# A change to a kernel

A Trainium2 kernel in raw Bass. Each change is traced through the code before it is run; then its result is given, and at the end why.

## The inputs

From the reference program:

~~~python
D_MODEL = 1024
BATCH = 1
SEQ = 256
DEPTH = 2
CHUNK = 64
N_MIXERS = 2
N_CONV_LAYERS = (DEPTH + 1) // 2
N_MLA_LAYERS = DEPTH // 2
D_FF = 2816
FFN_RES_WEIGHT = 0.5
CONV_WIDTH = 31
N_HEADS = 8
QK_NOPE = 128
QK_ROPE = 64
V_HEAD = 128
Q_LORA = 512
KV_LORA = 256
ROPE_THETA = 10000.0
Q_BLOCK = 128
RMS_EPS = 1e-6
POS_OFFSET_MAX = 65536
DEPTH_2 = 1
GRID_W = 64
CTX_LEN = 256
HG_HEADS = 4
HG_DK = 128
HG_DV = 128
HG_KEY = HG_HEADS * HG_DK
HG_VAL = HG_HEADS * HG_DV
HG_CHUNK = 64
ATT_HEADS = 8
ATT_KV_HEADS = 2
ATT_HEAD_DIM = 64
ATT_GROUPS = ATT_HEADS // ATT_KV_HEADS
ATT_Q = ATT_HEADS * ATT_HEAD_DIM
ATT_KV = ATT_KV_HEADS * ATT_HEAD_DIM
ROPE_AXIS_DIM = ATT_HEAD_DIM // 2
N_EXPERTS = 16
EC_CAPACITY_FACTOR = 2
EXPERT_FF = 1024
IN_SPLITS = (HG_KEY, HG_KEY, HG_KEY, HG_VAL, HG_VAL, ATT_Q, ATT_KV, ATT_KV, D_MODEL, D_MODEL)
IN_COLS = 3 * HG_KEY + 2 * HG_VAL + ATT_Q + 2 * ATT_KV + 2 * D_MODEL
N_MOD = 6
NORM_EPS = 1e-6
_drawn_inputs = setup_inputs
def setup_inputs(seed=0):
    out = dict(first_inputs(seed))
    for name, value in second_inputs(seed + 1).items():
        if name != "x":
            out[name + "_2"] = value
    return out
def setup_inputs(seed=0):
    import zlib
    import numpy as np
    out = dict(_drawn_inputs(seed))
    spreads = {}
    factors = {'ffn_norm1': 4.048,
     'mix_norm': 3.57,
     'ffn_norm2': 4.658,
     'conv_norm': 3.602,
     'mla_q_norm': 8.0,
     'mla_kv_norm': 8.0,
     'ctx_2': 4.542,
     'b_mod_2': 3.941,
     'norm2_g_2': 3.02,
     'hg_norm_g_2': 4.694,
     'q_norm_g_2': 8.0,
     'k_norm_g_2': 8.0}
    for name, (base, spread) in spreads.items():
        noise = np.random.default_rng([zlib.crc32(name.encode()), seed]).standard_normal(out[name].shape)
        drawn = base * np.exp(spread * noise) if base else spread * noise
        out[name] = __import__('jax').numpy.asarray(drawn.astype(out[name].dtype))
    for name, factor in factors.items():
        out[name] = (out[name] * factor).astype(out[name].dtype)
    return out
~~~

## The kernel

This version passes the check below. Parts that the changes do not touch are left out, as marked.

~~~python
from contextlib import ExitStack
import numpy as np
import concourse.bass as bass
from concourse import mybir
F32 = mybir.dt.float32
F32R = mybir.dt.float32r
I32 = mybir.dt.int32
U8 = mybir.dt.uint8
BF16 = mybir.dt.bfloat16
ALU = mybir.AluOpType
ACT = mybir.ActivationFunctionType
AX_X = mybir.AxisListType.X
P = 128
D = 1024
KD = D // P
T = 256
TT = T // P
FF = 2816
EPS = 1e-6
SLOTS = 6
SLOT = 2048
FF_CHUNK = 256
FF_STEPS = FF // FF_CHUNK
CONV_W = 31
MLA_HEADS, NOPE, ROPE, VH = 8, 128, 64, 128
Q_LORA, KV_LORA = 512, 256
UKV_KEYS, UKV_VALUES, ROPE_BANK = 2, ((4, 0), (4, 7)), 5
KEEP_WARM = 4
BEGUN = 5
MLA_SCALE = (NOPE + ROPE) ** -0.5
MASKED = -1e30
CHUNK = 64
N_MOD = 6
HG_HEADS = 4
ATT_HEADS, ATT_HD, ATT_KV = 8, 64, 2
ATT_SCALE = ATT_HD ** -0.5
EXPERTS, CAP, EFF = 16, 32, 1024
LEVELS = [64, 32, 16, 8, 4, 2, 1]
ROUND_WIDE, ROUND_DIAG = len(LEVELS), len(LEVELS) + 1
ROUNDS = len(LEVELS) + 2
STREAM = [("ffn0", 33), ("pw1", 8), ("mod_conv", 12), ("pw2", 4), ("ffn1", 33), ("ffn2", 33),
          ("mod_mla", 2), ("mla_a", 4), ("mod_latent", 2), ("uq", 4), ("ukv", 2), ("mod_rope", 2), ("mla_o", 4),
          ("ffn3", 33), ("mod_final", 2), ("w_in", 25), ("branch", 4), ("w_out", 4), ("experts", 12 * EXPERTS)]
FIRST = {}
_at = 0
for _name, _n in STREAM:
    FIRST[_name] = _at
    _at += _n
FOUR_FROM = FIRST["mod_final"]
PLACE = [n % SLOTS if n < FOUR_FROM else (n - FOUR_FROM) % 4 for n in range(FIRST["experts"])]
PRIOR = [max([m for m in range(n) if PLACE[m] == PLACE[n]], default=None) for n in range(len(PLACE))]
LOADS = [PLACE[:n + 1].count(PLACE[n]) for n in range(len(PLACE))]
LAST_IN = [max(n for n in range(len(PLACE)) if PLACE[n] == p) for p in range(4)]
SPLIT = ("ffn0", "pw1", "pw2", "ffn1", "ffn2", "ffn3")
HALF_BUFS = 4
WARM_UP = 12
HALF = {}
for _name, _n in STREAM:
    if _name in SPLIT:
        for _s in range(_n):
            HALF[FIRST[_name] + _s] = 2 * len(HALF)
X_PIECES = {"ffn0": 4, "pw1": 4, "pw2": 4, "ffn1": 4, "ffn2": 4, "ffn3": 4}
X_BEFORE = {name: sum(list(X_PIECES.values())[:i]) for i, name in enumerate(X_PIECES)}
NORMS = ("ffn0", "conv_in", "conv_out", "context", "ffn1", "ffn2", "mla", "mla_q", "mla_kv", "ffn3", "tokens", "final1")
NORM = {name: i + 1 for i, name in enumerate(NORMS)}
# ... lines 66 to 72 stand in the diff
NORMED = ("mla_q", "mla_kv")
XN = {name: i + 1 for i, name in enumerate(NORMED)}
NORM_PIECES = {"conv_out": 0, "context": 4, "mla": 8, "tokens": 12}
SHIFTED = {"context": 0, "tokens": 4}
UPDATES = {0: 0, 1: 2, 2: 3, 3: 5}
MOD_CHUNKS, MOD_EARLY = 12, 6
MOD_SLOT = [FIRST["mod_conv"] + 2 * _c for _c in range(MOD_EARLY)] + \
           [FIRST["mod_mla"], FIRST["mod_latent"], FIRST["mod_rope"], FIRST["mod_final"],
            FIRST["w_in"] + 18, FIRST["w_in"] + 21]
def w_in_slot(s):
    return FIRST["w_in"] + s + (0 if s < 18 else 2 if s == 18 else 4)
ROWS_FIRST = 32
ROWS_A = {"ffn_norm1": 0, "mix_norm": 16, "ffn_norm2": 32, "conv_norm": 48, "mla_q_norm": 56, "mla_kv_norm": 60,
          "final_norm": 62}
N_ROWS_A = 70
ROWS_B = {"c_2": 0, "c_ctx_2": 8, "b_mod_2": 16, "norm1_g_2": 64, "norm2_g_2": 72, "hg_lb_logits_2": 80,
          "hg_norm_g_2": 96, "final_norm_g_2": 100}
N_ROWS_B = 108
CONST = {}
def constant_table():
    p = np.arange(P)
    parts = {
        "ident": np.eye(P),
        "ones": np.ones((P, T)),
        "headsum": (p[:, None] // ATT_HD == p[None, :] // ATT_HD),
    }
    quad = p[:, None] % 32 == np.arange(32)[None, :]
    def rotation(half):
        m = np.zeros((P, P))
        for col in range(P):
            if col % (2 * half) < half:
                m[col + half, col] = -1.0
            else:
                m[col - half, col] = 1.0
        return m
    parts["rope_rot"] = rotation(ROPE // 2)
    parts["axial_rot"] = rotation(ATT_HD // 4)
    rows = np.repeat(np.arange(T // 64, dtype=np.float32), 64)
    cols = np.tile(np.arange(64, dtype=np.float32), T // 64)
    axis_dim = ATT_HD // 2
    freq = (np.float64(10000.0) ** (-np.arange(0, axis_dim, 2) / axis_dim)).astype(np.float32)
    d = p % ATT_HD
    ang = np.where((d // axis_dim == 0)[:, None], rows[None, :], cols[None, :]).astype(np.float32)
    ang = (ang * freq[d % (axis_dim // 2)][:, None]).astype(np.float32)
    parts["axial_cos"] = np.cos(ang.astype(np.float64))
    parts["axial_sin"] = np.sin(ang.astype(np.float64))
    parts["iota"] = np.tile(np.arange(1, CAP + 1), (P, 1))
    parts["group_sum"] = (p[:, None] % 32 == np.arange(EXPERTS)[None, :])
    parts["cond_sel"] = (p[:, None] % 32 == np.arange(2)[None, :])
    parts["mask_rows"] = (p[:, None] == 0) & (p[None, :] < CHUNK)
# ... lines 123 to 142 left out
def build(nc, x, positions, ffn_norm1, ffn1_w1, ffn1_w3, ffn1_w2, mix_norm, ffn_norm2, ffn2_w1, ffn2_w3, ffn2_w2,
# ... lines 144 to 155 left out
    with ExitStack() as ctx:
# ... lines 157 to 159 left out
        def sem(name):
            if name not in sems:
                sems[name] = ctx.enter_context(nc.semaphore(name))
            return sems[name]
        ps = ctx.enter_context(nc.psum_tensor("banks", [P, 8, 512], F32))
# ... lines 165 to 171 left out
        squares = sb("squares", [P, KD, 2 * T])
# ... lines 173 to 177 left out
        vec_a = sb("vec_a", [P, N_ROWS_A])
        vec_b = sb("vec_b", [P, N_ROWS_B])
        qk_gain = sb("qk_gain", [P, 2])
        w_dw_room = sb("w_dw_room", [P, KD * 32])
        w_dw = w_dw_room[:, 0:2 * CONV_W].rearrange("p (k w) -> p k w", w=CONV_W)
# ... lines 183 to 190 left out
        small = sb("small", [P, 64])
# ... lines 192 to 194 left out
        neg_max, exp_sum, exp_rinv = small[:, 8:10], small[:, 10:12], small[:, 12:14]
        h_root, h_rinv = small[:, 24:26], small[:, 26:28]
        row_gain, eps_sq = small[:, 0:KD], small[:, 30:31]
        router_shift = small[:, 32:32 + EXPERTS]
        pair_gain = small[:, 48:64].rearrange("p (a k) -> p a k", a=2)
        route = std[:, 0:T]
        zero_w = sb("zero_w", [P, 512], BF16)
        eps_col = sb("eps_col", [P, 1])
# ... lines 203 to 218 left out
        ident, ones = const("ident"), const("ones")
# ... lines 220 to 233 left out
        rows_a, rows_b, rows_dw = r0.take(P, rows=N_ROWS_A), r0.take(P, rows=N_ROWS_B), r0.take(D, rows=CONV_W)
        mask_in = r0.take(len(LEVELS) + 1, P).bitcast(I32)
        r1 = Region()
        PAD = CONV_W - 1
        WIDE = T + CONV_W - 3
# ... lines 239 to 241 left out
        mod_rows = gated[:, 0, :].rearrange("p (r c) -> p r c", r=2)
# ... lines 243 to 345 left out
        tiles = [pair[:, half * SLOT:half * SLOT + SLOT] for pair in pairs for half in range(2)] + apart
# ... lines 347 to 376 left out
        def tile_count(i):
            loads = range(i % TILES // 2 * 2, i - i % 2 + 1, TILES)
            return 16 if i == LAST_TILE else sum(16 * (2 if alone(n) and n != LAST_TILE - 1 else 1) for n in loads)
# ... lines 380 to 396 left out
        def _(sp):
# ... lines 398 to 403 left out
            a, b = CONST["ident"]
# ... lines 405 to 409 left out
            def rows_in(names):
                for name, rows, row, a in names:
                    src = as_rows(a)
                    sp.dma_start(rows[row:row + src.shape[0], :], src
                                 ).then_inc(sem("first_gains_in" if row < ROWS_FIRST and rows is rows_a else "rows_in"), 16)
            vectors = [(name, rows_a, row, vectors_a[name]) for name, row in ROWS_A.items()] + \
                      [(name, rows_b, row, vectors_b[name]) for name, row in ROWS_B.items()]
            rows_in(vectors[:2])
            def small_inputs():
                rows_in(vectors[2:])
                sp.dma_start(rows_dw, conv_w_dw[0]).then_inc(sem("rows_in"), 16)
                for j, g in enumerate((q_norm_g_2, k_norm_g_2)):
# ... lines 422 to 468 left out
            for j in range(KD):
                cols(FIRST["pw1"] + j, conv_w_pw1[0], D * (j % 2) + 256 * (j // 2), 256, KD)
# ... lines 471 to 475 left out
            def shift_pair(p):
                sp.wait_ge(sem("glu_ready"), p + 1)
# ... lines 478 to 566 left out
        def _(pe):
# ... lines 568 to 586 left out
            for k in range(KD):
                if k % 4 == 0:
                    pe.wait_ge(sem(f"x_in_{k // 4}"), 16)
                for t in range(TT):
                    last = pe.transpose(ps[:, k // 2, (k % 2) * T + t * P:(k % 2) * T + t * P + P],
                                        tok[:, t, k * P:k * P + P], ident)
                if k % 2 == 1:
                    last.then_inc(sem("x_turned"), 1)
                if k == 1:
                    pe.wait_ge(sem("first_gains_in"), 32)
                    pe.transpose(ps[:, 5, 0:ROWS_FIRST], rows_a[0:ROWS_FIRST, :], ident[0:ROWS_FIRST, 0:ROWS_FIRST]
                                 ).then_inc(sem("pe_mark"), 1)
            def sum_squares(m, k_tiles, n, bank, first=0, weights=None, at=0):
                per = k_tiles // SQ_PIECES[m]
                for i in range(k_tiles):
                    if i % per == 0:
                        pe.wait_ge(sem("squares_ready"), SQ_BEFORE[m] + i // per + 1)
                    w = ones[:, 0:P] if weights is None else weights[:, i:i + 1].to_broadcast([P, P])
                    last = mm(ps[:, bank, 0:n], w, squares[:, first + i, at:at + n],
                              start=(i == 0), stop=(i == k_tiles - 1))
                last.then_inc(sem("sumsq_ready"), 1)
# ... lines 608 to 637 left out
                    pe.wait_ge(sem("hid_split_ready"), steps + c + 1 + more)
                    for o in range(2):
                        wait_split(n, o, more_slot)
                        for d in range(KD):
                            last = mm3(ps[:, d // 2, (d % 2) * T:(d % 2) * T + T], n, o, d,
                                       lambda part: hid_split[:, c % 2, part, o, :],
                                       start=False, stop=False, skip_group_check=True)
                            if final and o == 1 and d in (1, 3, 5):
                                last.then_inc(sem("ffn_out"), 1)
                        last.then_inc(half_done, 1)
                up(n0, 4, 0, first=True)
                if f == 0:
                    pe.wait_ge(sem("consts_in"), 16)
                    pe.wait_ge(sem("h_loaded"), 4)
                    for b in range(4):
                        clear(b)
                else:
                    norm_sums()
                up(n0 + 1, 6, 0, between=norm_sums if f == 0 else None)
                pe.wait_ge(sem("std_ready"), NORM[f"ffn{f}"])
                with pe.Fori(0, FF_STEPS // 2) as i:
                    for j in range(2):
                        n = n0 + 2 + 3 * j
                        b = 4 + (1 + j) % 2
                        up(n, b, 6 * i)
                        up(n + 1, b + 2, 6 * i)
                        down(n + 2, j, 6 * i, 2 * i)
                down(n0 + 32, FF_STEPS - 1, 0, 0, final=True)
            def split_product(n, bank, first=None):
                for o in range(2):
                    wait_split(n, o)
                    for k in range(KD):
                        if first is not None and o == 0 and k % 2 == 0:
                            wait_x(first, k // 2 + 1)
                        last = mm3(ps[:, bank, o * T:o * T + T], n, o, k, lambda part: x_split[:, part, k, :],
                                   start=(k == 0), stop=(k == KD - 1))
                    last.then_inc(half_done, 1)
            def square_product(name, n_slots, src, bank0=0, k_tiles=KD, half_cols=256, halves=None, begun=0):
                for j in range(n_slots):
                    n = FIRST[name] + j
                    wait_full(pe, n)
                    per = half_cols // P
                    for o in range(per):
                        tile = j * per + o
                        for k in range(begun if tile == 0 else 0, k_tiles):
                            if halves is not None and tile == 0 and k % 4 == 0:
                                pe.wait_ge(sem(halves), k // 4 + 1)
                            last = mm(ps[:, bank0 + tile // 2, (tile % 2) * T:(tile % 2) * T + T],
                                      slot(n)[:, k * half_cols + o * P:k * half_cols + o * P + P], src[:, k, :],
                                      start=(k == 0), stop=(k == k_tiles - 1))
# ... lines 688 to 693 stand in the diff
                    pe.wait_ge(sem("glu_scaled"), j // 2 - 1)
# ... lines 695 to 707 stand in the diff
                    wait_full(pe, n)
                    for j in range(4):
                        last = mm(ps[32 * j:32 * j + 32, bank, :], cond[:, 4 * half + j, :],
                                  slot(n)[:, 512 * j:512 * j + 512], start=(half == 0), stop=(half == 1))
                    done(last)
            def turn_mod(c, rows, bank, column):
                pe.wait_ge(sem("mod_copied"), c + 1)
                for b in range(4):
                    last = mm(ps[:, bank, column + 2 * b:column + 2 * b + 2], rows[:, c % 2, P * b:P * b + P],
                              const("cond_sel"), start=True, stop=True)
                last.then_inc(sem("mod_turned"), 1)
            def taps(pair):
                pe.wait_ge(sem(f"pair_shifted_{pair}"), 16 * 16)
                for a in range(2):
                    j = 2 * pair + a
                    pe.wait_ge(sem("taps_spread"), j - 1)
                    for m in range(8):
                        for g in range(4):
                            last = mm(ps[32 * g:32 * g + 32, PAIR_BANK[pair], a * T:a * T + T],
                                      tap_room(j)[:, g, 32 * m:32 * m + 32], shifted[pair][:, a, g, 4 * m:4 * m + T],
                                      start=(m == 0), stop=(m == 7))
                last.then_inc(sem("pe_mark"), 1)
            def early_mod(c):
                if c >= 2:
                    pe.wait_ge(sem("mod_copied"), c - 1)
                mod_product(c, cond_pad, 5 + c % 2)
# ... lines 734 to 748 stand in the diff
                for t in range(TT):
# ... lines 750 to 757 stand in the diff
            for _ in range(KEEP_WARM):
                mm(banks(5, 1), zero_w[:, 0:P], zero_w[:, :], start=True, stop=True)
            for j in range(4):
                split_product(FIRST["pw2"] + j, j, first="pw2" if j == 0 else None)
                if j == 1:
                    pe.wait_ge(sem("std_ready"), NORM["context"])
                    turn_mod(MOD_EARLY - 1, mod_rows, 4, T + 8 * (MOD_EARLY - 1))
            pe.wait_ge(sem("mod_ready"), 2)
            ffn(1)
            ffn(2)
            sum_squares("mla", KD, T, 4)
            mod_product(6, cond_late, 5)
            keep_warm(6)
            for j in range(4):
                n = FIRST["mla_a"] + j
                wait_full(pe, n)
                if j < 3:
                    for o in range(2):
                        for k in range(KD):
                            if j == 0 and o == 0 and k % 2 == 0:
                                pe.wait_ge(sem("piece_normed"), NORM_PIECES["mla"] + k // 2 + 1)
                            last = mm(ps[:, j, o * T:o * T + T], slot(n)[:, k * 256 + o * P:k * 256 + o * P + P],
                                      x_in[:, k, :], start=(k == 0), stop=(k == KD - 1))
                else:
                    for k in range(KD):
                        for o in range(2):
                            last = mm(ps[64 * o:64 * o + 64, j, 0:T], slot(n)[:, k * ROPE:k * ROPE + ROPE],
                                      x_in[:, k, :], start=(k == 0), stop=(k == KD - 1))
                done(last)
                if j == 0:
                    turn_mod(6, mod_rows_late, 7, 0)
                if j == 2:
                    sum_squares("mla_q", 4, T, 4)
            pe.wait_ge(sem("mod_taken"), 1)
            sum_squares("mla_kv", 2, T, 7, 4)
            mod_product(7, cond_late, 5)
            pe.wait_ge(sem("xn_ready"), XN["mla_q"])
            for j in range(4):
                n = FIRST["uq"] + j
                wait_full(pe, n)
                if j >= 2:
                    pe.wait_ge(sem("uq_taken"), j - 1)
                b = 0 if j % 2 == 0 else 5
                for o in range(2):
                    for k in range(4):
                        mm(ps[:, b, o * T:o * T + T], slot(n)[:, k * 384 + 192 * o:k * 384 + 192 * o + P],
                           latent_n[:, k, :], start=(k == 0), stop=(k == 3))
                for k in range(4):
                    for o in range(2):
                        c = k * 384 + 192 * o + NOPE
# ... lines 808 to 814 left out
            for j in range(2):
# ... lines 816 to 832 left out
                if j == 0:
                    pe.wait_ge(sem("uq_taken"), 4)
                    flat = rope_in.rearrange("p a t -> p (a t)")
                    for c, (a, b) in enumerate(((0, 512), (512, 1024), (1024, 1280))):
                        last = mm(ps[:, ROPE_BANK + c, 0:b - a], const("rope_rot"), flat[:, a:b], start=True, stop=True)
                    last.then_inc(sem("pe_mark"), 1)
# ... lines 839 to 851 left out
            def mla_turn(hd):
# ... lines 853 to 855 left out
                for b in range(3):
                    last = pe.transpose(ps[:, 3 + hd % 2, b * P:b * P + P], mla_p[:, hd % 3, b * P:b * P + P], ident)
# ... lines 858 to 887 left out
            sum_squares("tokens", KD, T, 4, weights=row_gain)
# ... lines 889 to 904 left out
            def project(step):
# ... lines 906 to 923 left out
                if name == "i":
                    wait_rest(s, 1)
                    lo = w_rest[:, PLACE[n], :, :]
                    for t in range(4):
                        for k in range(KD):
                            tokens = slice(t * P, t * P + P)
                            for part, (x_, w_) in enumerate(((x_hi, w_hi(s)), (x_hi, lo), (x_rest, w_hi(s)))):
# ... lines 931 to 949 left out
                    last.then_inc(sem("pe_mark"), 1)
# ... lines 951 to 968 left out
            for dr in range(2):
                for s in range(TT):
                    for hd in range(HG_HEADS):
                        last = pe.transpose(ps[:, 2 * dr + s, hd * P:hd * P + P], key_dec[:, dr, hd, s * P:s * P + P], ident)
            last.then_inc(sem("pe_mark"), 1)
# ... lines 974 to 980 left out
            last.then_inc(sem("pe_mark"), 1)
# ... lines 982 to 987 left out
            last.then_inc(sem("pe_mark"), 1)
            for t in range(4):
                last = pe.transpose(ps[:, 0, t * P:t * P + P], att_v[:, t, :], ident)
            last.then_inc(sem("pe_mark"), 1)
# ... lines 992 to 1001 left out
            last.then_inc(sem("pe_mark"), 1)
# ... lines 1003 to 1010 left out
            last.then_inc(sem("pe_mark"), 1)
# ... lines 1012 to 1019 left out
            last.then_inc(sem("pe_mark"), 1)
# ... lines 1021 to 1028 left out
            last.then_inc(sem("pe_mark"), 1)
            pe.wait_ge(sem("hg_normed"), 1)
            pe.wait_ge(sem("proj_taken"), EARLY + 2)
            def att_scores(i):
                pair, t = i // TT, i % TT
                if i >= 2:
                    pe.wait_ge(sem("att_exp"), 2 * (i - 1))
                for half in range(2):
                    rows = slice(64 * half, 64 * half + 64)
                    last = mm(ps[:, 2 * (i % 2) + half, :], att_qr[rows, pair, t * P:t * P + P], att_kr[rows, pair // 2, :],
                              start=True, stop=True)
                last.then_inc(sem("att_scores"), 1)
            def att_turn(i):
                pe.wait_ge(sem("att_p"), i + 1)
                pe.wait_ge(sem("proj_taken"), EARLY + LATER)
                for half in range(2):
                    if i >= 1:
                        pe.wait_ge(sem("att_pt"), 2 * (i - 1) + half + 1)
                    for b in range(4):
                        last = pe.transpose(ps[:, 6 + half, b * P:b * P + P], att_p[:, i % 2, half, b * P:b * P + P], ident)
                    last.then_inc(sem("att_p_turned"), 1)
            def att_values(i):
                pair, t = i // TT, i % TT
                pe.wait_ge(sem("att_pt"), 2 * i + 2)
                v = slice((pair // 2) * ATT_HD, (pair // 2) * ATT_HD + ATT_HD)
                c = (pair % 2) * T + t * P
                for b in range(4):
                    for half in range(2):
                        last = mm(ps[64 * half:64 * half + 64, 4 + pair // 2, c:c + P], att_v[:, b, v],
# ... lines 1058 to 1085 left out
            def seed(t, half):
                mm(banks(2 * t + half, 1), zero_w[:, 0:P], zero_w[:, :], start=True, stop=False, skip_group_check=True)
                for k in range(4):
                    last = mm(ps[:, 2 * t + half, k * P:k * P + P], h[:, 4 * half + k, t * P:t * P + P], ident,
# ... lines 1090 to 1119 left out
            routed(4).then_inc(sem("pe_mark"), 1)
            for a in range(2):
                pe.wait_ge(sem("squares_ready"), SQ_ALL + 4 + a)
                last = row_sums(h_sq[:, 3, a, :], stop=(a == 1))
            last.then_inc(sem("pe_mark"), 1)
# ... lines 1125 to 1128 left out
            last.then_inc(sem("pe_mark"), 1)
            seed(0, 0)
            pe.wait_ge(sem("aff_ready"), 1)
            for t in range(TT):
                last = pe.transpose(ps[0:EXPERTS, 4, t * P:t * P + P], aff[:, t, :], ident)
            last.then_inc(sem("pe_mark"), 1)
# ... lines 1135 to 1138 left out
            for i in range(4):
                for r in range(4):
                    last = mm(ps[32 * r:32 * r + 32, 7, 4 * i:4 * i + 4],
                              ident.rearrange("p (c i) -> p i c", i=4)[:, i, :], gain_mod[:, 2:4, r:KD:4],
                              start=True, stop=True)
            last.then_inc(sem("pe_mark"), 1)
            pe.wait_ge(sem("std_ready"), len(NORMS) + 1)
            for k in range(KD):
                last = mm(ps[64 * (k // 4):64 * (k // 4) + 64, 5, (k % 4) * P:(k % 4) * P + P],
                          mod[:, 5 * KD + k, 0:1].to_broadcast([P, 64]), ident, start=True, stop=True)
            last.then_inc(sem("pe_mark"), 1)
            pe.wait_ge(sem("slots_chosen"), 1)
            for t in range(TT):
                last = pe.transpose(ps[:, 6, t * EXPERTS:(t + 1) * EXPERTS], slot_t[0:EXPERTS, t * P:t * P + P],
                                    ident[0:EXPERTS, 0:EXPERTS])
            last.then_inc(sem("pe_mark"), 1)
# ... lines 1155 to 1160 left out
            def spread(e):
                pe.wait_ge(sem("pick_cur_ready"), e + 1)
                for t in range(TT):
                    for g in (0, 32, 64, 96):
                        last = mm(ps[g:g + 32, 7, T + t * P:T + t * P + P], pick_cur[:, t, :], ident, start=True, stop=True)
# ... lines 1166 to 1181 left out
            def expert(e):
# ... lines 1183 to 1215 left out
                for k in range(4):
                    for half in range(2):
                        own = ident.rearrange("p (j half s) -> p half j s", half=2, s=CAP)[:, half, :, :]
# ... lines 1219 to 1244 left out
        def _(act):
            fn = act.activation
            act.wait_ge(sem("gains_ready"), 1)
            def square(src, first, n):
                k_tiles = src.shape[1]
                fn(squares[:, first:first + k_tiles, 0:n], src, ACT.Square).then_inc(sem("squares_ready"), 1)
            def square_pieces(before):
                fn(small[:, 28:29], eps_col[:, 0:1], ACT.Sqrt)
# ... lines 1253 to 1255 left out
            def root(m, bank, dim, region=0, n=T, eps=eps_col):
                act.wait_ge(sem("sumsq_ready"), NORM[m])
                fn(std[:, region:region + n], ps[:, bank, 0:n], ACT.Sqrt, bias=eps[:, 0:1],
# ... lines 1259 to 1267 left out
            def split_hi_slot(n, columns=True):
                for o in range(2):
                    split_hi(n, o, columns)
            def start_products(n0, gain, updates, norm, bank):
                if n0 not in (FIRST["ffn0"], FIRST["ffn1"]):
                    split_hi_slot(n0)
# ... lines 1274 to 1287 left out
                        ins.then_inc(sem("x_hi"), 1)
                if n0 == FIRST["ffn0"]:
                    wait_full(act, n0)
                    split_hi(n0, 1)
                split_hi(n0 + 1, 0)
                if n0 == FIRST["ffn0"]:
                    act.wait_ge(sem("h_loaded"), 4)
                square(h[:, :, :], 0, T)
                split_hi(n0 + 1, 1)
                if n0 != FIRST["pw1"]:
                    split_hi(n0 + 2, 0)
                root(norm, bank, D)
            def ffn(f, gain):
                n0 = FIRST[f"ffn{f}"]
                steps = FF_STEPS * f
                start_products(n0, gain, UPDATES[f], f"ffn{f}", 7)
                def gate(c, more):
                    act.wait_ge(sem("gate_scaled"), steps + c + 1 + more)
                    fn(silu_gate[:, c % 2, :], silu_gate[:, c % 2, :], ACT.Silu).then_inc(sem("silu_ready"), 1)
                def hidden_hi(c, more):
                    act.wait_ge(sem("hidden_ready"), steps + c + 1 + more)
                    fn(hid_split[:, c % 2, 0, :, :], hidden[:, c % 2, :, :], ACT.Copy).then_inc(sem("hid_hi"), 1)
                def chunk(j, i, last=False):
                    n = n0 + 2 + 3 * j
                    split_hi(n, 1, True, 12 * i, 16 * i)
                    hidden_hi(j, 2 * i)
                    for s in (1, 2):
                        for o in range(2):
                            split_hi(n + s, o, s < 2, 12 * i, 16 * i)
                    split_hi(n + 3, 0, not last, 12 * i, 16 * i)
                    gate(1 + j, 2 * i)
                gate(0, 0)
                with act.Fori(0, FF_STEPS // 2 - 1) as i:
                    chunk(0, i)
                    chunk(1, i)
                chunk(FF_STEPS - 3, 0)
                chunk(FF_STEPS - 2, 0, last=True)
                split_hi(n0 + 32, 1, columns=False)
                hidden_hi(FF_STEPS - 1, 0)
            def gains(name, layer):
                return vec_a[:, ROWS_A[name] + KD * layer:ROWS_A[name] + KD * layer + KD]
            def shift(m, c, half, row=0):
                for k in range(KD):
                    if k % 2 == 0:
                        act.wait_ge(sem("piece_normed"), NORM_PIECES[m] + k // 2 + 1)
                    o = xn[:, k, half * T:half * T + T]
                    ins = fn(o, o, ACT.Identity, bias=mod[:, row + k, c:c + 1])
                    if k % 2 == 1:
                        ins.then_inc(sem("modulated"), 1)
            ffn(0, gains("ffn_norm1", 0))
            start_products(FIRST["pw1"], gains("mix_norm", 0), 1, "conv_in", 4)
# ... lines 1339 to 1344 stand in the diff
                for g in range(4):
# ... lines 1346 to 1352 stand in the diff
                fn(glu_sig[:, i % 2, :], glu_sig[:, i % 2, :], ACT.Sigmoid).then_inc(sem("glu_sig_ready"), 1)
            def take_taps(pair):
                act.wait_ge(sem("pe_mark"), PE_MARK[f"taps_summed_{pair}"])
                fn(conv_acc[:, 2 * pair:2 * pair + 2, :], ps[:, PAIR_BANK[pair], :].rearrange("p (a t) -> p a t", t=T),
                   ACT.Copy).then_inc(sem("taps_copied"), 1)
            def mod_copy(c, rows, bank):
                wait_done(act, MOD_SLOT[c] + 1)
                if c >= 2:
                    act.wait_ge(sem("mod_turned"), c - 1)
                fn(rows[:, c % 2, :], ps[:, bank, :], ACT.Copy).then_inc(sem("mod_copied"), 1)
            def square_pair(pair):
                if pair > 0:
# ... lines 1365 to 1386 stand in the diff
                fn(x_split[:, 0, 2 * g:2 * g + 2, :], x_g, ACT.Silu)
                fn(x_g, x_g, ACT.Silu).then_inc(sem("x_hi"), 1)
            root("context", 4, D, region=T)
            split_hi_slot(FIRST["pw2"] + 1)
            mod_copy(5, mod_rows, 6)
            split_hi_slot(FIRST["pw2"] + 2)
            split_hi_slot(FIRST["pw2"] + 3)
            act.wait_ge(sem("floor_logits"), 1)
            fn(lb_tmp[:, 0:2], lb_tmp[:, 0:2], ACT.Exp).then_inc(sem("floor_exp"), 1)
            split_hi_slot(FIRST["ffn1"])
            shift("context", 1, 0)
            fn(cond_late, cond_pad, ACT.Copy)
            ffn(1, gains("ffn_norm2", 0))
            ffn(2, gains("ffn_norm1", 1))
            square_pieces(4 * 3)
            root("mla", 4, D)
            mod_copy(6, mod_rows_late, 5)
            act.wait_ge(sem("angles_ready"), 1)
            fn(sin_t, ang, ACT.Sin).then_inc(sem("trig_ready"), 1)
            fn(cos_t, turns, ACT.Sin).then_inc(sem("trig_ready"), 1)
            fn(small[:, 29:30], eps_col[:, 0:1], ACT.Sqrt)
            wait_done(act, FIRST["mla_a"] + 1)
            square(banks(0, 2).rearrange("p (k t) -> p k t", t=T), 0, T)
            wait_done(act, FIRST["mla_a"] + 2)
            square(banks(2, 1).rearrange("p (k t) -> p k t", t=T), 4, T)
            root("mla_q", 4, Q_LORA)
            wait_done(act, FIRST["mla_a"] + 3)
            fn(rope_in[:, 4, :], ps[:, 3, 0:T], ACT.Copy)
            root("mla_kv", 7, KV_LORA, region=T)
            mod_copy(7, mod_rows_late, 5)
            for j in range(4):
                b = 0 if j % 2 == 0 else 5
                wait_done(act, FIRST["uq"] + j)
                fn(q_nope[:, 2 * j:2 * j + 2, :].rearrange("p a t -> p (a t)"), ps[:, b, :], ACT.Copy)
                fn(rope_in[:, j, :], ps[:, b + 1, 0:T], ACT.Copy).then_inc(sem("uq_taken"), 1)
            for j in range(2):
                wait_done(act, FIRST["ukv"] + j)
                fn(k_nope[:, 4 * j:4 * j + 4, :].rearrange("p a t -> p (a t)"), banks(UKV_KEYS, 2), ACT.Copy)
                for t in range(TT):
                    ins = fn(v_tok[:, t, 4 * j:4 * j + 4, :].rearrange("p a v -> p (a v)"), ps[:, UKV_VALUES[j][t], :], ACT.Copy)
                ins.then_inc(sem("ukv_taken"), 1)
            def mla_exp(hd):
                act.wait_ge(sem("mla_max"), hd + 1)
                if hd >= 3:
                    act.wait_ge(sem("mla_turned"), hd - 2)
                for t in range(TT):
                    a, b = (0, P) if t == 0 else (P, 3 * P)
                    fn(mla_p[:, hd % 3, a:b], ps[:, hd % 3, a:b], ACT.Exp, bias=mla_stat[:, 0, hd, t:t + 1],
                       scale=MLA_SCALE, accum_out=mla_stat[:, 1, hd, t:t + 1]).then_inc(sem("mla_exp"), 1)
            def mla_copy(hd):
# ... lines 1437 to 1441 left out
            for i in range(MLA_HEADS + 2):
                if i < MLA_HEADS:
                    mla_exp(i)
                if i == 4:
                    mod_copy(8, mod_rows_late, 7)
# ... lines 1447 to 1460 left out
            mod_copy(9, mod_rows_late, 5)
# ... lines 1462 to 1472 left out
            def taken(step):
                name, s = PROJ[step]
                b = proj_bank(step)
                if name == "ak":
                    act.wait_ge(sem("pe_mark"), PE_MARK["ak_product"])
# ... lines 1478 to 1531 left out
            act.wait_ge(sem("pe_mark"), PE_MARK["key_dec_turned"])
            act.wait_ge(sem("round_ready"), ROUNDS)
            fn(key_dec_t.rearrange("p d s c -> p (d s c)"), banks(0, 4), ACT.Copy).then_inc(sem("key_dec_t_ready"), 1)
            act.wait_ge(sem("pe_mark"), PE_MARK["att_sumsq"])
            fn(att_rinv, banks(4, 4), ACT.Ln, bias=eps_col[:, 0:1], scale=1.0 / ATT_HD).then_inc(sem("att_log"), 1)
            act.wait_ge(sem("att_log"), 1)
            fn(att_rinv, att_rinv, ACT.Exp, scale=-0.5).then_inc(sem("att_rstd"), 1)
            act.wait_ge(sem("pe_mark"), PE_MARK["state_product"])
            fn(state0.rearrange("p d h v -> p (d h v)"), banks(2, 2), ACT.Copy).then_inc(sem("state_ready"), 1)
            act.wait_ge(sem("pe_mark"), PE_MARK["values_turned"])
            fn(att_v.rearrange("p b c -> p (b c)"), ps[:, 0, :], ACT.Copy).then_inc(sem("values_taken"), 1)
            mod_copy(10, mod_rows_end, 6)
# ... lines 1544 to 1546 left out
            act.wait_ge(sem("pe_mark"), PE_MARK["hg_out"])
            fn(o_sq.rearrange("p a t -> p (a t)"), banks(2, 2), ACT.Square).then_inc(sem("hg_sq_ready"), 1)
            mod_copy(11, mod_rows_end, 6)
            act.wait_ge(sem("pe_mark"), PE_MARK["hg_sumsq"])
            o_flat = o_hg.rearrange("p a t -> p (a t)")
            fn(o_flat, banks(0, 2), ACT.Ln, bias=eps_col[:, 0:1], scale=1.0 / P).then_inc(sem("hg_log"), 1)
# ... lines 1553 to 1555 left out
            act.wait_ge(sem("pe_mark"), PE_MARK["shift_routed"])
# ... lines 1557 to 1581 left out
            fn(small[:, 28:29], eps_col[:, 0:1], ACT.Sqrt)
            for piece in range(3):
                act.wait_ge(sem("h_updated"), 4 * 6 + piece + 1)
                fn(h_sq[:, piece, :, :], h[:, 2 * piece:2 * piece + 2, :], ACT.Square).then_inc(sem("squares_ready"), 1)
            for a in range(2):
                act.wait_ge(sem("h_updated"), 4 * 7 + a)
                fn(h_sq[:, 3, a, :], h[:, KD - 2 + a, :], ACT.Square).then_inc(sem("squares_ready"), 1)
            act.wait_ge(sem("pe_mark"), PE_MARK["rows_summed"])
            fn(h_root.unsqueeze(2), ps[:, 5:7, 0:1], ACT.Sqrt, bias=eps_col[:, 0:1], scale=1.0 / D
# ... lines 1591 to 1598 left out
            act.wait_ge(sem("pe_mark"), PE_MARK["gains_paired"])
            fn(pair_gain.rearrange("p a (j i) -> p a j i", i=4),
               ps[:, 7, 0:2 * KD].rearrange("p (i a j) -> p a j i", i=4, a=2), ACT.Copy)
            act.wait_ge(sem("pe_mark"), PE_MARK["gates_turned"])
# ... lines 1603 to 1633 left out
            fn(small[:, 20:21], eps_col[:, 0:1], ACT.Sqrt)
            for t in range(TT):
                act.wait_ge(sem("moe_out"), t + 1)
                fn(xn_flat[:, t * D:t * D + D], banks(2 * t, 2), ACT.Square,
                   accum_out=small[:, 16 + t:17 + t]).then_inc(sem("row_sums"), 1)
                act.wait_ge(sem("row_sums"), t + 1)
                fn(small[:, 18 + t:19 + t], small[:, 16 + t:17 + t], ACT.Sqrt, bias=eps_col[:, 0:1], scale=1.0 / D
                   ).then_inc(sem("row_roots"), 1)
        @block.vector
        def _(dve):
# ... lines 1644 to 1653 left out
            dve.memset(eps_col[:, :], EPS)
            dve.memset(eps_sq, EPS * EPS)
            dve.wait_ge(sem("pe_mark"), PE_MARK["first_gains_turned"])
# ... lines 1657 to 1688 left out
            def gains(name, layer=0):
                return vec_a[:, ROWS_A[name] + KD * layer:ROWS_A[name] + KD * layer + KD]
# ... lines 1691 to 1713 left out
            def ffn(f, after_slot=None, after=None):
# ... lines 1715 to 1717 left out
                dve.wait_ge(sem("squares_ready"), SQ_BEFORE[f"ffn{f}"] + 1)
# ... lines 1719 to 1776 left out
            ffn(0, after_slot=FIRST["pw1"], after=("pw1", gains("mix_norm", 0)))
            dve.wait_ge(sem("h_updated"), 4 * 1)
            split_lo_slot(FIRST["pw1"] + 1)
            root("conv_in")
            dve.wait_ge(sem("pe_mark"), PE_MARK["rows_turned"])
            step(dve.tensor_copy(vec_b[:, :], ps[:, 5, 0:N_ROWS_B]))
            step(dve.tensor_copy(vec_a[:, ROWS_FIRST:N_ROWS_A], ps[:, 5, N_ROWS_B + ROWS_FIRST:N_ROWS_B + N_ROWS_A]))
            dve.tensor_copy(w_dw_room[:, 0:2 * CONV_W], ps[:, 6, 0:2 * CONV_W]
# ... lines 1785 to 1790 left out
            split_lo_slot(FIRST["pw1"] + 2)
            split_lo_slot(FIRST["pw1"] + 3)
            tap_done = {}
            def glu_scale(pair):
                wait_done(dve, FIRST["pw1"] + 2 * pair + 1)
                scale = rstd[:, 0:T].unsqueeze(1).to_broadcast([P, 2, T])
                dve.tensor_tensor(glu_sig[:, pair % 2, :].rearrange("p (a t) -> p a t", t=T),
                                  ps[:, (2 * pair + 1) % 4, :].rearrange("p (a t) -> p a t", t=T), scale, ALU.mult
                                  ).then_inc(sem("glu_gate_scaled"), 1)
                if pair == 3:
                    dve.wait_ge(sem("pair_shifted_1"), 16 * 16)
                dve.tensor_tensor(conv_pair(pair)[:, :, PAD:PAD + T],
                                  ps[:, (2 * pair) % 4, :].rearrange("p (a t) -> p a t", t=T), scale, ALU.mult
                                  ).then_inc(sem("glu_scaled"), 1)
            def glu(pair):
                dve.wait_ge(sem("glu_scaled"), pair + 1)
                dve.wait_ge(sem("glu_sig_ready"), pair + 1)
                u = conv_pair(pair)[:, :, PAD:PAD + T]
                dve.tensor_tensor(u, u, glu_sig[:, pair % 2, :].rearrange("p (a t) -> p a t", t=T), ALU.mult
                                  ).then_inc(sem("glu_ready"), 1)
# ... lines 1811 to 1818 left out
            def taps(*runs):
                for i in range(max(last - first for j, first, last in runs)):
                    for j, first, last in runs:
                        w = first + i
                        if w >= last:
                            continue
                        u, acc = conv_pair(0)[:, j, w:w + T], conv_acc[:, j, :]
                        if w == 0:
                            dve.wait_ge(sem("vectors_ready"), 1)
                            dve.wait_ge(sem("glu_ready"), j // 2 + 1)
                            settle()
                            step(dve.tensor_scalar(acc, u, w_dw[:, j, 0:1], None, ALU.mult))
                            tap_done[j] = steps[0]
                            continue
                        dve.wait_ge(sem("dve_step"), tap_done[j])
                        ins = dve.scalar_tensor_tensor(acc, u, w_dw[:, j, w:w + 1], acc, ALU.mult, ALU.add)
                        if w < CONV_W - 1:
                            step(ins)
                            tap_done[j] = steps[0]
                        else:
                            ins.then_inc(sem("conv_done"), 1)
            glu_scale(0)
            split_lo_slot(FIRST["pw1"] + 4)
            glu(0)
            taps((0, 0, 4), (1, 0, 4))
            split_lo_slot(FIRST["pw1"] + 5)
            glu_scale(1)
            taps((0, 4, 6), (1, 4, 6))
# ... lines 1847 to 1849 left out
            split_lo_slot(FIRST["pw1"] + 6)
            taps((0, 6, 9), (1, 6, 9))
            split_lo_slot(FIRST["pw1"] + 7)
            spread_taps(4)
            glu_scale(2)
            taps((0, 9, 11), (1, 9, 11))
            glu(2)
            spread_taps(5)
            taps((0, 11, 16), (1, 11, 16))
            glu_scale(3)
            taps((0, 16, 18), (1, 16, 18))
# ... lines 1861 to 1863 left out
            taps((0, 18, CONV_W), (1, 18, CONV_W))
            split_lo_slot(FIRST["pw2"])
            dve.wait_ge(sem("taps_copied"), 3)
            normed("conv_out", x_in, conv_acc, gains("conv_norm"))
            x_lo("pw2")
            split_lo_slot(FIRST["pw2"] + 1)
            root("context", T)
            split_lo_slot(FIRST["pw2"] + 2)
            split_lo_slot(FIRST["pw2"] + 3)
            r = ROWS_B["hg_lb_logits_2"]
# ... lines 1874 to 1888 left out
            def mod_take(first, n, bank, column):
                dve.wait_ge(sem("mod_turned"), first + n)
                row = ROWS_B["b_mod_2"] + 4 * first
# ... lines 1892 to 1894 left out
            def mod_gain(i, first, c, g):
                return dve.scalar_tensor_tensor(gain_mod[:, i, :], mod[:, first:first + KD, c], 1.0,
                                                vec_b[:, ROWS_B[g]:ROWS_B[g] + KD], ALU.add, ALU.mult)
# ... lines 1898 to 1903 left out
            normed("context", xn[:, :, 0:T], xn[:, :, 0:T], gain_mod[:, 1, :], region=T, rooted=True)
# ... lines 1905 to 1933 left out
            r = ROWS_A["mla_q_norm"]
# ... lines 1935 to 1943 left out
            dve.wait_ge(sem("pe_mark"), PE_MARK["rope_turned"])
# ... lines 1945 to 2031 left out
            for dr, (key, log) in enumerate(((key_f, log_f), (key_b, log_b))):
# ... lines 2033 to 2131 left out
            dve.wait_ge(sem("pe_mark"), PE_MARK["att_turned"])
# ... lines 2133 to 2150 left out
            r = ROWS_B["hg_norm_g_2"]
# ... lines 2152 to 2184 left out
            for k in range(KD):
# ... lines 2186 to 2191 left out
                if k == 5:
                    dve.wait_ge(sem("squares_ready"), SQ_ALL + 2)
                    step(dve.tensor_tensor(h_sq[:, 0, :, :], h_sq[:, 0, :, :], h_sq[:, 1, :, :], ALU.add))
                    settle()
                    dve.wait_ge(sem("squares_ready"), SQ_ALL + 3)
                    dve.tensor_tensor(h_sq[:, 0, :, :], h_sq[:, 0, :, :], h_sq[:, 2, :, :], ALU.add
                                      ).then_inc(sem("squares_added"), 1)
            dve.wait_ge(sem("pe_mark"), PE_MARK["routed"])
            dve.tensor_copy(route, ps[:, 4, 0:T]).then_inc(sem("route_taken"), 1)
            dve.wait_ge(sem("std_ready"), len(NORMS) + 1)
            step(dve.reciprocal(h_rinv, h_root))
            dve.wait_ge(sem("pe_mark"), PE_MARK["scores_summed"])
# ... lines 2204 to 2215 left out
            dve.wait_ge(sem("pe_mark"), PE_MARK["aff_turned"])
# ... lines 2217 to 2231 left out
            dve.wait_ge(sem("pe_mark"), PE_MARK["slots_turned"])
# ... lines 2233 to 2260 left out
            for t in range(TT):
                dve.wait_ge(sem("row_roots"), t + 1)
                step(dve.reciprocal(small[:, 22 + t:23 + t], small[:, 18 + t:19 + t]))
                settle()
                for half in range(2):
                    dve.scalar_tensor_tensor(tok[:, t, 512 * half:512 * half + 512], ps[:, 2 * t + half, :],
                                             small[:, 22 + t:23 + t], gain_row[:, 512 * half:512 * half + 512],
# ... lines 2268 to 2286 left out
~~~

## The check

Each version is built for the chip and then run in the instruction-level simulator with its race detector on. The run must end, and the outputs must be finite and agree with the reference within bounds. A version can fail by a data race, a semaphore race, a deadlock, NaN or inf, wrong values, a read of memory that it has not written, or a refusal by the build. The simulator fills memory that was never written with NaN and refuses most reads of bytes that still belong to an earlier tile.

## Change 1, to the kernel above

~~~diff
--- before.py
+++ after.py
@@ -66,7 +66,7 @@
 SQ_PIECES = {name: 4 if name in ("conv_out", "mla", "tokens") else 0 if name == "final1" else 1 for name in NORMS}
 SQ_ALL = sum(SQ_PIECES.values())
 SQ_BEFORE = {name: sum(SQ_PIECES[m] for m in NORMS[:i]) for i, name in enumerate(NORMS)}
-PE_MARKS = ("first_gains_turned", "rows_turned", "taps_summed_1", "taps_summed_2", "taps_summed_3", "ctx_turned", "rope_turned", "ak_product", "key_dec_turned",
+PE_MARKS = ("first_gains_turned", "rows_turned", "taps_summed_1", "taps_summed_2", "ctx_turned", "taps_summed_3", "rope_turned", "ak_product", "key_dec_turned",
             "att_sumsq", "state_product", "values_turned", "att_turned", "hg_out", "hg_sumsq", "shift_routed", "routed",
             "rows_summed", "scores_summed", "aff_turned", "gains_paired", "gates_turned", "slots_turned")
 PE_MARK = {name: i + 1 for i, name in enumerate(PE_MARKS)}
@@ -688,6 +688,13 @@
                     done(last)
             pe.wait_ge(sem("gains_ready"), 1)
             ffn(0)
+            pe.wait_ge(sem("rows_in"), 16 * (len(ROWS_A) - 2 + len(ROWS_B) + 1))
+            pe.transpose(ps[:, 5, 0:N_ROWS_B], rows_b, ident[0:N_ROWS_B, 0:N_ROWS_B])
+            pe.transpose(ps[:, 5, N_ROWS_B:N_ROWS_B + N_ROWS_A], rows_a, ident[0:N_ROWS_A, 0:N_ROWS_A])
+            for k in range(KD):
+                last = pe.transpose(ps[:, 6, k * CONV_W:(k + 1) * CONV_W], rows_dw[:, k * P:k * P + P],
+                                    ident[0:CONV_W, 0:CONV_W])
+            last.then_inc(sem("pe_mark"), 1)
             for j in range(KD):
                 n = FIRST["pw1"] + j
                 if j >= 4 and j % 2 == 0:
@@ -695,13 +702,6 @@
                 split_product(n, j % 4, first="pw1" if j == 0 else None)
                 if j == 0:
                     sum_squares("conv_in", KD, T, 4)
-                    pe.wait_ge(sem("rows_in"), 16 * (len(ROWS_A) - 2 + len(ROWS_B) + 1))
-                    pe.transpose(ps[:, 5, 0:N_ROWS_B], rows_b, ident[0:N_ROWS_B, 0:N_ROWS_B])
-                    pe.transpose(ps[:, 5, N_ROWS_B:N_ROWS_B + N_ROWS_A], rows_a, ident[0:N_ROWS_A, 0:N_ROWS_A])
-                    for k in range(KD):
-                        last = pe.transpose(ps[:, 6, k * CONV_W:(k + 1) * CONV_W], rows_dw[:, k * P:k * P + P],
-                                            ident[0:CONV_W, 0:CONV_W])
-                    last.then_inc(sem("pe_mark"), 1)
             def mod_product(c, cond, bank):
                 for half in range(2):
                     n = MOD_SLOT[c] + half
@@ -734,15 +734,12 @@
                 if c >= 1:
                     turn_mod(c - 1, mod_rows, 4, T + 8 * (c - 1))
             pe.wait_ge(sem("cond_ready"), 1)
-            pe.wait_ge(sem("glu_ready"), KD // 2)
             early_mod(0)
             taps(1)
             early_mod(1)
+            pe.wait_ge(sem("glu_scaled"), KD // 2)
             taps(2)
             early_mod(2)
-            pe.wait_ge(sem("taps_copied"), 1)
-            taps(3)
-            early_mod(3)
             pe.wait_ge(sem("taps_copied"), 2)
             pe.wait_ge(sem("ctx_in"), 16)
             for k in range(KD):
@@ -750,8 +747,11 @@
                     last = pe.transpose(ps[:, k // 2, (k % 2) * T + t * P:(k % 2) * T + t * P + P],
                                         tok[:, t, k * P:k * P + P], ident)
             last.then_inc(sem("pe_mark"), 1)
+            taps(3)
+            early_mod(3)
+            pe.wait_ge(sem("squares_ready"), SQ_BEFORE["context"] + 1)
+            sum_squares("conv_out", KD, T, 7)
             early_mod(4)
-            sum_squares("conv_out", KD, T, 7)
             early_mod(5)
             sum_squares("context", KD, T, 4, at=T)
             pe.wait_ge(sem("mod_copied"), 5)
@@ -1339,6 +1339,8 @@
             act.wait_ge(sem("vectors_ready"), 1)
             fn(cond_pad[:, :, 0:2], vec_b[:, 0:2 * KD].rearrange("p (c k) -> p k c", c=2), ACT.Silu
                ).then_inc(sem("cond_ready"), 1)
+            split_hi_slot(FIRST["pw1"] + 2)
+            split_hi_slot(FIRST["pw1"] + 3)
             rows = ps[:, 6, 2 * CONV_W:KD * CONV_W].rearrange("p (k w) -> p k w", w=CONV_W)
             for first in range(4):
                 n = 8 if first < 3 else 7
@@ -1346,7 +1348,7 @@
                     fn(w_tap[32 * first:32 * first + 32, :, g, 0:n],
                               rows[32 * g:32 * g + 32, :, first:first + 4 * n - 3:4], ACT.Copy)
             for i in range(KD // 2):
-                if i < KD // 2 - 1:
+                if 0 < i < KD // 2 - 1:
                     split_hi_slot(FIRST["pw1"] + 2 * i + 2)
                     split_hi_slot(FIRST["pw1"] + 2 * i + 3)
                 act.wait_ge(sem("glu_gate_scaled"), i + 1)
@@ -1365,22 +1367,25 @@
                     act.wait_ge(sem("taps_copied"), pair)
                 square(conv_acc[:, 2 * pair:2 * pair + 2, :], 2 * pair, T)
             mod_copy(0, mod_rows, 5)
+            fn(small[:, 28:29], eps_col[:, 0:1], ACT.Sqrt)
             take_taps(1)
+            square_pair(1)
             mod_copy(1, mod_rows, 6)
             take_taps(2)
+            square_pair(2)
             mod_copy(2, mod_rows, 5)
-            take_taps(3)
-            mod_copy(3, mod_rows, 6)
-            act.wait_ge(sem("conv_done"), 2)
-            for pair in range(4):
-                square_pair(pair)
             act.wait_ge(sem("pe_mark"), PE_MARK["ctx_turned"])
             ctx_rows = banks(0, 4).rearrange("p (k t) -> p k t", t=T)
             fn(xn[:, :, 0:T], ctx_rows, ACT.Copy).then_inc(sem("ctx_copied"), 1)
-            mod_copy(4, mod_rows, 5)
             fn(squares[:, :, T:2 * T], ctx_rows, ACT.Square).then_inc(sem("squares_ready"), 1)
+            act.wait_ge(sem("conv_done"), 2)
+            square_pair(0)
+            take_taps(3)
+            square_pair(3)
+            mod_copy(3, mod_rows, 6)
             split_hi_slot(FIRST["pw2"])
             root("conv_out", 7, D)
+            mod_copy(4, mod_rows, 5)
             for g in range(4):
                 act.wait_ge(sem("piece_normed"), NORM_PIECES["conv_out"] + g + 1)
                 x_g = x_in[:, 2 * g:2 * g + 2, :]
~~~

### Trace

1. Hunks in diff order.
 - PE_MARKS: `ctx_turned` moves before `taps_summed_3`, so taps_summed_1=3, taps_summed_2=4, ctx_turned=5, taps_summed_3=6.
 - PE: the transposes of `rows_b`, `rows_a` and `rows_dw` into banks 5 and 6, with their `rows_in` wait, move from after pw1 product 0 to right after `ffn(0)`.
 - PE: the wait `glu_ready >= 4` before `early_mod(0)` goes. A wait `glu_scaled >= 4` comes before `taps(2)`, and `taps_copied >= 1` before `taps(3)` goes.
 - PE: `taps(3)` and `early_mod(3)` move after the context transposes (banks 0 to 3). A wait on `squares_ready` is added, and `sum_squares("conv_out")` (bank 7) moves before `early_mod(4)`.
 - ACT: the high splits of pw1+2 and pw1+3 move before the `w_tap` copies, and the loop guard becomes `0 < i < 3`.
 - ACT: square, take, mod_copy and context steps are reordered, with one Sqrt into `small[:, 28:29]` added.

2. Marks against PE issue order. The first two marks stay first_gains=1 and rows_turned=2. PE then issues taps(1)=3, taps(2)=4, the context transposes=5 and taps(3)=6. rope_turned stays 7. The table matches.

3. Do the moved row transposes overwrite live banks? In `ffn(0)`, step c uses bank 4+c%2 and that bank+2. Step 9 holds 5 and 7; step 10 holds 4 and 6. The final `down` waits `hid_split_ready` for step 10, count 11. The hidden tile of step 10 consumes its gate and up banks, and step 9 was consumed for count 10. So banks 5 and 6 have been read. Nothing in pw1 products 0 to 3 touches 5 or 6.

4. Can the earlier `rows_in` wait deadlock? SP's call of `small_inputs()` is in left-out lines. The old order does not settle it. pw1+7 reuses the slot of pw1+1, which DVE's `split_lo_slot(FIRST["pw1"] + 1)` frees before its rows_turned wait, so a call after the whole pw1 load loop need not have hung. A call before that loop serves the new place too. The exact line is not visible.

5. ACT splits moved up. `HALF_BUFS` is 4, two slots. Splitting pw1+2 needs PE done with pw1+0, and pw1+3 needs pw1+1. DVE issues `split_lo_slot(FIRST["pw1"] + 1)` before its rows_turned wait, so both products can finish. For i=0 the guard skips slots 2 and 3; i=1 splits 4, 5; i=2 splits 6, 7. Each slot is split once, in order.

6. `w_tap` copies read bank 6 on ACT, now later. First PE rewrite of bank 6 is `early_mod(1)` (5 + 1%2). Before it, `taps(1)` waits `pair_shifted_1`; SP's shift waits `glu_ready >= 2`, which needs `glu_sig_ready >= 2`, issued by ACT after the copies. That chain closes bank 6.

7. Bank 5 for `early_mod(0)`, now without `glu_ready`. DVE reads bank 5 into `vec_b` and `vec_a` as `step` instructions. PE at pw1 j=6 waits `glu_scaled >= 2`. The second `glu_scale` follows `taps((0, 0, 4), ...)`, which calls `settle()`. Both reads are finished.

8. Banks 0 to 3 hold pw1 products 4 to 7 until `glu_scale(2)` and `(3)`. Does `taps(1)` write there? `PAIR_BANK` is in left-out lines. In the old order `taps(3)` preceded context transposes into banks 0 to 3 that waited only `taps_copied >= 2`, so pair 3 lies outside 0 to 3. The old wait `taps_copied >= 1` before `taps(3)` suggests pairs 1 and 3 share a bank; with 5, 6 used by mod and 4 by turned columns, that is bank 7. The added `glu_scaled >= 4` is needed by the context transposes into banks 0 to 3, since `glu_scale(3)` reads banks there. This fits, though the table is unseen.

9. Bank 7 afterwards. New `taps(3)` follows `taps_copied >= 2`, so pair 1's copy is done. `sum_squares("conv_out")` writes bank 7 after `squares_ready >= SQ_BEFORE["context"] + 1`. SQ_BEFORE is 2 for conv_out and 6 for context, so the wait is 7. ACT increments in order pair 1 (3), pair 2 (4), context (5), pair 0 (6), pair 3 (7). Count 7 follows `take_taps(3)` and all five squares. Without that wait the individual counts would name wrong pieces; with it they are already met. It also frees banks 0 to 3 for pw2.

10. Deadlock walk of the mod pipeline. `early_mod(1)` turns 0 after copy 0. `early_mod(2)` waits `mod_copied >= 2` in its turn; ACT does copy 1 after taking taps 1, already issued by PE. ACT copy 2 waits `mod_turned >= 1`. PE then needs `taps_copied >= 2`, which ACT gives before copy 2. `early_mod(3)` turns 2 after `mod_copied >= 3`, given before the context copy. ACT copy 3 needs turned 2, from `early_mod(2)`. PE's wait for 7 needs nothing beyond `taps(3)` and DVE's `conv_done`.

11. ACT now does `split_hi_slot(FIRST["pw2"])` and `root("conv_out")` before copy 4. pw2 is stream slot 53, whose prior is 47, the first slot of mod chunk 3, consumed by `early_mod(3)`. PE sums conv_out before `early_mod(4)`, so the root is fed. `early_mod(4)` turns 3 with `mod_copied >= 4`, given before the root. Copy 4 needs turned 3, from `early_mod(3)`. `early_mod(5)` needs `mod_copied >= 4` and then 5. No cycle appears.

12. Does an SBUF alias lose its order? `mod_rows` is `gated[:, 0, :]`, and copies may now run while DVE's `glu(3)` reads `glu_sig[:, 1, :]`. Likewise `xn` and the context squares are written before `taps(3)` and DVE's last taps finish. The placement of `glu_sig`, `shifted` and `tap_room` is in left-out lines. `squares` is its own tensor in the printed code, and no printed line makes any of these overlap. The question stays open as a risk.

13. Remaining reads. `square_pair(1)` waits `taps_copied >= 1`, `square_pair(2)` waits 2 and `square_pair(3)` waits 3, by its own line; `square_pair(0)` follows `conv_done >= 2`. The old squares of conv_in were consumed before `root("conv_in")` on ACT. `small[:, 28:29]` overlaps none of the printed named columns.

14. Weighing. Marks, counts and banks agree with the new order. The riskiest new access is the conv_out sum with permuted increments into bank 7, closed by the added `squares_ready` wait of 7. The forecast is a pass; the main doubt is a hidden buffer alias that the removed `glu_ready` wait used to cover, which would appear as a data race.

Verdict before the run: it passes the check (chance of passing: 66 in 100).

### Result

The version passed the check. It also gave the right result on a Trainium2 chip.

## Why change 1 passed

A near version failed with a data race:

~~~text
RaceCondition: Single-core race (core 0)
READ(squares) without proper synchronization with prior op WRITE(squares) which is Activation instruction #156, but this READ is only synchronized with Activation instructions through #153.
Prior Instruction I-8310 : ACT Activation wait:S[conv_done]>=2 out=[dt.float32@squares_set:[[4096, 128], [512, 2], [1, 256]]] in=[dt.float32@xn_set+256:[[4096, 128], [512, 2], [1, 256]], 0, 1, 0] func=ActivationFunctionType.Square  update:S[squares_ready]++1
[cut]
~~~

From that version to this one:

~~~diff
--- before.py
+++ after.py
@@ -66,6 +66,5 @@
 SQ_PIECES = {name: 4 if name in ("conv_out", "mla", "tokens") else 0 if name == "final1" else 1 for name in NORMS}
 SQ_ALL = sum(SQ_PIECES.values())
-SQ_ORDER = NORMS[:2] + ("context", "conv_out") + NORMS[4:]
-SQ_BEFORE = {name: sum(SQ_PIECES[m] for m in SQ_ORDER[:i]) for i, name in enumerate(SQ_ORDER)}
+SQ_BEFORE = {name: sum(SQ_PIECES[m] for m in NORMS[:i]) for i, name in enumerate(NORMS)}
 PE_MARKS = ("first_gains_turned", "rows_turned", "taps_summed_1", "taps_summed_2", "ctx_turned", "taps_summed_3", "rope_turned", "ak_product", "key_dec_turned",
             "att_sumsq", "state_product", "values_turned", "att_turned", "hg_out", "hg_sumsq", "shift_routed", "routed",
@@ -751,4 +750,5 @@
             taps(3)
             early_mod(3)
+            pe.wait_ge(sem("squares_ready"), SQ_BEFORE["context"] + 1)
             sum_squares("conv_out", KD, T, 7)
             early_mod(4)
~~~

The easiest break is the order of the squares. ACT now increments `squares_ready` for pair 1 (3), pair 2 (4), context (5), pair 0 (6) and pair 3 (7). PE's `sum_squares("conv_out", ...)` still reads tiles 0 to 7 in order, asking for 3, 4, 5 and 6. Its first wait is met by pair 1, although it reads pair 0's tiles. The added `pe.wait_ge(sem("squares_ready"), SQ_BEFORE["context"] + 1)` asks for 6 + 1 = 7. That is the last of the five increments, so every piece is written before the first read.

The near version lacked that line and put context ahead of conv_out in `SQ_ORDER`. The conv_out waits became 4 to 7, and the first was met by pair 2. The message shows this: the unsynchronised write is the Square with `wait:S[conv_done]>=2` over two 256-column tiles at the start of `squares`, which is `square_pair(0)`. The read is likely the sum's first matmul; the message does not name it.

In the kernel before the change, ACT squared pairs 0, 1, 2, 3 and then context, so each count named its own piece.

The rule comes from the code and the message: of the increments on a semaphore that one engine's compute raises, a count proves only those issued up to it, in their actual order.

The trace in hindsight. The forecast was right. Step 9 decided it: it lists the increments as 3, 4, 5, 6, 7 in the new order, gets 7 for the added wait, and says that without it "the individual counts would name wrong pieces", which the near run shows. Steps 4, 8 and 12 rest on left-out lines: where SP calls `small_inputs()` (step 4 does not treat a call inside the pw1 load loop), the `PAIR_BANK` table and the buffer placement. The pass shows that no hang or race came from them in the simulator, and the chip result was right. The near message also places the `conv_acc` source at `xn_set+256` with step 512, so it shares a tensor with `xn[:, :, 0:T]` in separate columns, which bears on step 12's doubt about `xn`.

To carry over. When a change reorders the producers that increment one shared semaphore, list the new increments with their counts and match each consumer's wait to the exact piece it reads. A reader that takes the pieces in another order needs, before each piece, a count that covers that piece; waiting for the count of the last one first, as here, is enough.
